# A change to a kernel

A Trainium2 kernel in raw Bass. Each change is traced through the code before it is run; then its result is given, and at the end why.

## The inputs

From the reference program:

~~~python
D_MODEL = 1024
BATCH = 1
SEQ = 512
DEPTH = 1
HGRN_HEADS = 4
HGRN_DK = 128
HGRN_DV = 128
HGRN_WIDTH = HGRN_HEADS * HGRN_DV
HGRN_CHUNK = 64
ATT_HEADS = 8
ATT_DH = 64
ATT_WIDTH = ATT_HEADS * ATT_DH
IDX_HEADS = 8
IDX_DIM = 64
TOPK_MAX = 256
Q_BLOCK = 128
N_BUCKETS = 32
MAX_DISTANCE = 128
MIX_WIDTH = HGRN_WIDTH + ATT_WIDTH
FFN_HIDDEN = -(-8 * D_MODEL // (3 * 256)) * 256
EPS = 1e-6
PROJ_SIZES = (HGRN_HEADS * HGRN_DK,
              HGRN_HEADS * HGRN_DK,
              HGRN_WIDTH,
              HGRN_WIDTH,
              ATT_WIDTH,
              ATT_WIDTH,
              ATT_WIDTH,
              IDX_HEADS * IDX_DIM,
              IDX_DIM,
              IDX_HEADS)
PROJ_TOTAL = sum(PROJ_SIZES)
PROJ_SPLITS = tuple(int(v) for v in np.cumsum(PROJ_SIZES)[:-1])
kernel_name = "hymba_hgrn2_dsa_sandwich_block"
_drawn_inputs = setup_inputs
def setup_inputs(seed: int = 0) -> dict:
    key = jax.random.key(seed)
    ks = jax.random.split(key, 14)
    f32 = jnp.float32
    n = lambda k, shape, s: jax.random.normal(k, shape, f32) * s
    return {
        "x": n(ks[0], (BATCH, SEQ, D_MODEL), 1.0),
        "w_in": n(ks[1], (DEPTH, D_MODEL, PROJ_TOTAL), D_MODEL ** -0.5),
        "lb_logits": n(ks[2], (DEPTH + 1, HGRN_HEADS * HGRN_DK), 0.5),
        "hgrn_gnorm": 1.0 + n(ks[3], (DEPTH, HGRN_DV), 0.1),
        "rel_bias": n(ks[4], (N_BUCKETS, ATT_HEADS), 0.5),
        "w_o": n(ks[5], (DEPTH, MIX_WIDTH, D_MODEL), MIX_WIDTH ** -0.5),
        "norm_pre_mix": 1.0 + n(ks[6], (DEPTH, D_MODEL), 0.1),
        "norm_post_mix": 1.0 + n(ks[7], (DEPTH, D_MODEL), 0.1),
        "norm_pre_ffn": 1.0 + n(ks[8], (DEPTH, D_MODEL), 0.1),
        "norm_post_ffn": 1.0 + n(ks[9], (DEPTH, D_MODEL), 0.1),
        "w_gate": n(ks[10], (DEPTH, D_MODEL, FFN_HIDDEN), D_MODEL ** -0.5),
        "w_up": n(ks[11], (DEPTH, D_MODEL, FFN_HIDDEN), D_MODEL ** -0.5),
        "w_down": n(ks[12], (DEPTH, FFN_HIDDEN, D_MODEL), FFN_HIDDEN ** -0.5),
    }
def setup_inputs(seed=0):
    import zlib
    import numpy as np
    out = dict(_drawn_inputs(seed))
    spreads = {}
    factors = {}
    for name, (base, spread) in spreads.items():
        noise = np.random.default_rng([zlib.crc32(name.encode()), seed]).standard_normal(out[name].shape)
        drawn = base * np.exp(spread * noise) if base else spread * noise
        out[name] = __import__('jax').numpy.asarray(drawn.astype(out[name].dtype))
    for name, factor in factors.items():
        out[name] = (out[name] * factor).astype(out[name].dtype)
    return out
~~~

## The kernel

This version passes the check below. Parts that the changes do not touch are left out, as marked.

~~~python
from contextlib import ExitStack
import numpy as np
import concourse.bass as bass
from concourse import mybir
P = 128
F32 = mybir.dt.float32
F32R = mybir.dt.float32r
U32 = mybir.dt.uint32
ALU = mybir.AluOpType
ACT = mybir.ActivationFunctionType
HEADS_A, DK = 4, 128
HEADS_B, DH = 8, 64
# ... lines 13 to 25 left out
def hymba_layer(nc, x, w_in, lb_logits, hgrn_gnorm, rel_bias, w_o, norm_pre_mix, norm_post_mix,
                norm_pre_ffn, norm_post_ffn, w_gate, w_up, w_down, onehot, out):
    _, S, D = x.shape
    F = w_gate.shape[2]
    TB = S // P
    KT = D // P
    FT = F // P
# ... lines 33 to 35 left out
    CH = KT * 256
# ... lines 37 to 43 left out
    SEG = {"f": W, "q": 0, "i": 2 * W, "g": 3 * W, "aq": 4 * W, "ak": 5 * W, "av": 6 * W, "iq": 7 * W}
# ... lines 45 to 48 left out
    J_FF = len(chunks)
    for c in range(FT // 2):
        chunks += [("gate", c), ("up", c)]
    J_DN = len(chunks)
    chunks += [("down", c) for c in range(FT // 2)]
    NCH = len(chunks)
# ... lines 55 to 70 left out
    UNITS = TB * HEADS_B
    DOTS = (TB - 1) * HEADS_B
    TURN_LAG, PV_LAG = 3, 5
    unit_order = [(0, h) for h in range(HEADS_B - 2)] + [(1, h) for h in range(5)] + [(0, HEADS_B - 2), (0, HEADS_B - 1)]
    unit_order += [(1, h) for h in range(5, HEADS_B)] + [(b, h) for b in range(2, TB) for h in range(HEADS_B)]
# ... lines 76 to 81 stand in the diff
        def sb(name, shape, dt=F32):
            return ctx.enter_context(nc.sbuf_tensor(name, shape, dt))
        def sem(name):
            return ctx.enter_context(nc.semaphore(name))
# ... lines 86 to 91 stand in the diff
        N1, N2 = FT * 2 * S, 7936
        low = ExitStack()
        A1 = low.enter_context(nc.sbuf_tensor("A1", [P, N1], F32))
        low.close()
        with ExitStack() as low:
            low.enter_context(nc.sbuf_tensor("A1_front", [P, 6144], F32))
            QK = low.enter_context(nc.sbuf_tensor("QK", [P, 3, HEADS_B, S], F32R))
# ... lines 99 to 105 stand in the diff
        mirror = sb("mirror", [P, P])
        M0 = sb("M0", [P, P])
        iw = sb("iw", [P, TB, HEADS_B])
        ss = sb("ss", [P, 40])
        ms = sb("ms", [P, 40])
        rstd = sb("rstd", [P, 40])
        mhalf = sb("mhalf", [P, 16])
        lbt = sb("lbt", [P, 2, HEADS_A])
        lbw = sb("lbw", [P, 6, HEADS_A])
        gn = sb("gn", [P, 1])
        eB = sb("eB", [P, HEADS_A, TB])
# ... lines 117 to 121 left out
        def a1(o, n):
            return A1[:, o:o + n]
        QS, QX, KS = QK[:, 0], QK[:, 1], QK[:, 2]
# ... lines 125 to 141 left out
        yb = [a1(2048, 512), a1(2560, 512)]
        scr = [a1(6144 + 1024 * i, 1024) for i in range(TB)]
        qT, kT = A2[:, 0:2048], A2[:, 2048:4096]
        x2 = A2[:, 0:4096].rearrange("p (t d) -> p t d", t=TB)
        bT = A2[:, 4096:6144]
        DECAY = {1: bT}
        at = 2048
        for z in LEVELS[1:]:
            DECAY[z] = a1(at, 2048 // z)
            at += 2048 // z
        DECAY[P] = eB[:, :, :].rearrange("p h c -> p (h c)")
# ... lines 153 to 163 stand in the diff
        s_gin = sem("gain_in_landed")
        s_ones = sem("row_of_ones")
        s_gps0 = sem("gain_in_psum")
        s_small = sem("small_landed")
        s_raw = [sem(f"raw_landed{i}") for i in range(2)]
# ... lines 169 to 173 left out
        s_lo = sem("w_lo_ready")
# ... lines 175 to 187 left out
        s_hlo = sem("hT_lo_ready")
# ... lines 189 to 238 left out
        s_yla = sem("recurrent_yT_lo_ready")
        s_yhi = sem("attention_yT_hi_ready")
        s_ylo = sem("attention_yT_lo_ready")
        s_mid = sem("x_and_gains_landed")
        s_wo = sem("mix_out_psum")
# ... lines 244 to 252 stand in the diff
        s_out = sem("out_stored")
        def hb(t, h):
            return t[:, h * S:(h + 1) * S]
        def block_done(i):
            if not 0 <= i - PV_LAG < UNITS:
# ... lines 258 to 271 left out
        def evacuated(eng, g):
            eng.wait_ge(s_ev[g % 4], g // 4 + 1)
# ... lines 274 to 279 left out
        def turned_to_sbuf(eng, u, copy):
            n = (unit_order[u][0] + 1) * P
            eng.wait_ge(s_ptp, u + 1)
            if u >= 2:
                eng.wait_ge(s_pv, u - 1)
            copy(PT[u % 2][:, 0:n], PS[:, 2 + u % 2, 0:n]).then_inc(s_pts[u % 2], 1)
        def used(eng, j):
            if j < J_WO:
                eng.wait_ge(s_proj, sum(g[0] <= j for g in groups))
            elif j < J_FF:
                eng.wait_ge(*((s_wo, TB) if j >= J_FF - 2 else (s_rows, j - J_WO + 1)))
            elif j < J_DN:
                eng.wait_ge(s_gu, 2 * (j - J_FF + 1))
            else:
                eng.wait_ge(s_rows, KT // 2 - 2 + j - J_DN + 1)
        def raw_src(j):
            kind, c = chunks[j]
            if kind == "ikw":
                return wi[:, 8 * W:8 * W + IKW].rearrange("(k p) n -> p k n", p=P)
            if kind in ("wo", "down"):
                src = wo if kind == "wo" else wd
                return src[c * 2 * P:(c + 1) * 2 * P, :].rearrange("(k p) n -> p k n", p=P)
            if kind in ("i", "av"):
                return wi[c * 4 * P:(c + 1) * 4 * P, SEG[kind]:SEG[kind] + W].rearrange("(k p) n -> p k n", p=P)
            src = {"gate": wg, "up": wu}.get(kind, wi)
            lo = c * 256 + SEG.get(kind, 0)
            return src[:, lo:lo + 256].rearrange("(k p) n -> p k n", p=P)
# ... lines 307 to 309 left out
        def raw_view(j):
            if j == J_IKW:
                return raw_ikw.rearrange("p (k n) -> p k n", k=KT)
            return view(raw[:, ring_of(j) % 2, :], j)
        def raw_landed(eng, j):
            if j == J_IKW:
# ... lines 316 to 334 stand in the diff
                return t[:, 0:KT * IKW].rearrange("p (k n) -> p k n", k=KT)
            return t.rearrange("p (k n) -> p k n", k={"wo": 2, "down": 2, "i": KT // 2, "av": KT // 2}.get(kind, KT))
        def upper(t, z, c=None):
            return t.rearrange("p (n u z) -> p n u z", u=2, z=z)
        def chunks_of(t, e):
# ... lines 340 to 344 left out
        def early(l):
            return Z[l % 2][:, 1024:2048]
# ... lines 347 to 350 left out
        ctx.enter_context(nc.allow_non_contiguous_dma(reason="lower bounds and group gains go one per partition"))
        block = ctx.enter_context(nc.Block())
        @block.sync
        def _(sp):
            for t in range(TB):
                if t == 2:
                    sp.dma_start(raw_view(0)[:, 0:4, :], raw_src(0)[:, 0:4, :]).then_inc(s_raw_half, 16)
                sp.dma_start(xin[:, t, :], x_d[t * P:(t + 1) * P, :]).then_inc(s_x[t], 16)
            sp.dma_start(raw_view(0)[:, 4:8, :], raw_src(0)[:, 4:8, :]).then_inc(s_raw[0], 16)
            sp.dma_start(lbt[:, :, :], lb_logits.rearrange("r (h p) -> p r h", p=P)).then_inc(s_small, 16)
            sp.dma_start(gn[:, :], hgrn_gnorm.rearrange("a p -> p a")).then_inc(s_small, 16)
# ... lines 362 to 374 stand in the diff
                    sp.wait_ge(s_fin, 2 * t + half + 1)
                    sp.dma_start(out_d[t * P:(t + 1) * P, c], x2[:, t, c]).then_inc(s_out, 16)
            sp.wait_ge(s_out, 16 * 2 * TB)
        @block.gpsimd
        def _(pool):
            n_chain = [0]
            def link(ins):
                n_chain[0] += 1
                ins.then_inc(s_pool, 1)
                pool.wait_ge(s_pool, n_chain[0])
# ... lines 385 to 397 left out
            pool.tensor_tensor(w_split(0)[1][:, 0:4, :], raw_view(0)[:, 0:4, :], w_split(0)[0][:, 0:4, :].bitcast(F32),
                               ALU.subtract).then_inc(s_lo_half, 1)
# ... lines 400 to 417 left out
            pool.dma_start(gscr, grow[:, S - NEAR:S + P].unsqueeze(1).to_broadcast([HEADS_B, P, NEAR + P])).then_inc(s_gst, 16)
# ... lines 419 to 426 left out
            for i, z in enumerate(LEVELS):
                halves = DECAY[z].rearrange("p (n u) -> p n u", u=2)
                pool.tensor_tensor(DECAY[2 * z].unsqueeze(2), halves[:, :, 0:1], halves[:, :, 1:2], ALU.mult).then_inc(s_T, 1)
# ... lines 430 to 455 left out
            for u in range(UNITS):
# ... lines 457 to 464 left out
                M = M0[:, :] if b == 0 else SC[b]
                pool.tensor_tensor(BM[u % 3][:, 0:n], M, Bh[:, h, (TB - 1 - b) * P:S], ALU.subtract).then_inc(s_bm, 1)
            pool.wait_ge(s_bm, UNITS)
            for t in range(TB):
                pool.dma_start(x2[:, t, :], x_d[t * P:(t + 1) * P, :]).then_inc(s_mid, 16)
            for k in range(TB):
                pool.wait_ge(s_ss, norm("mix", k))
# ... lines 472 to 477 stand in the diff
                inv_of(12 + t)
        @block.scalar
        def _(act):
            def split(j):
                raw_landed(act, j)
                slot_free(act, j)
                act.activation(w_split(j)[0], raw_view(j), ACT.Copy).then_inc(s_hi, 1)
            def turn_hi(n, banks, t):
                act.wait_ge(s_hps, n + 1)
                act.activation(hT_hi[:, :, t * P:(t + 1) * P],
                               PS[:, banks:banks + 2, :].rearrange("p a (k t) -> p (a k) t", t=P),
                               ACT.Copy).then_inc(s_hhi, 1)
            act.dma_start(gain_row, norm_pre_mix).then_inc(s_gin, 16)
            def square_in(t):
# ... lines 492 to 494 left out
                act.activation(ya[:, 0:D], xin[:, t, :], ACT.Square, accum_out=ss[:, t:t + 1]).then_inc(s_sq, 1)
                act.wait_ge(s_sq, t + 1)
                act.activation(ms[:, t:t + 1], ss[:, t:t + 1], ACT.Copy, scale=1.0 / D, bias=EPS).then_inc(s_ss, 1)
            def split_first_rest():
                raw_landed(act, 0)
                act.activation(w_split(0)[0][:, 4:8, :], raw_view(0)[:, 4:8, :], ACT.Copy).then_inc(s_hi, 1)
# ... lines 501 to 512 left out
            act.activation(g_sb[:, S:S + P], PS[0:HEADS_B, 7, 0:P], ACT.Copy).then_inc(s_gsb, 1)
# ... lines 514 to 517 left out
            def evac(g, heads=(0, 1)):
# ... lines 519 to 523 left out
                if kind in ("iq", "aq"):
                    if kind == "aq":
                        act.wait_ge(s_o, TB)
                    for e in range(2):
                        scale = -DH ** -0.5 if kind == "aq" else 1.0
                        act.activation(QS[0:DH, 2 * h + e, :], ps[e * DH:(e + 1) * DH, :], ACT.Copy, scale=scale)
                        act.activation(QX[DH:P, 2 * h + e, :], ps[e * DH:(e + 1) * DH, :], ACT.Copy,
                                       scale=scale).then_inc(s_sth, 1)
                elif kind == "ak":
                    for e in heads:
                        act.activation(KS[0:DH, 2 * h + e, :], ps[e * DH:(e + 1) * DH, :], ACT.Copy).then_inc(s_sth, 1)
                elif kind == "ikw":
                    act.wait_ge(s_hx, TB)
                    act.activation(KS[0:DH, 0, :], ps[0:DH, :], ACT.Copy)
                    act.activation(iwT[DH:IKW, :], ps[DH:IKW, :], ACT.Copy).then_inc(s_sth, 2)
                elif kind == "f":
                    if g == first_group["f"]:
                        act.wait_ge(s_grow, 16)
                    act.activation(hb(kT, h), ps, ACT.Sigmoid).then_inc(done, 1)
                elif kind in ("q", "g"):
                    act.activation(hb(qT if kind == "q" else gT, h), ps, ACT.Sigmoid).then_inc(s_sig, 1)
                elif kind == "i":
                    if c == 1:
                        even, odd = (first_group["i"] + 2 * m) % 4, (first_group["i"] + 2 * m + 1) % 4
                        act.activation(V[:, 2 * m * W:(2 * m + 1) * W], PS[:, even, :], ACT.Copy).then_inc(s_ev[even], 1)
                        act.activation(Vn[:, m, :], PS[:, odd, :], ACT.Copy).then_inc(s_ev[odd], 1)
# ... lines 550 to 591 left out
            for g, (j, kind, c, m) in enumerate(groups):
# ... lines 593 to 617 left out
                if g == G_OFF:
                    for i in range(len(PAIRS)):
                        act.wait_ge(s_off, i + 1)
                        act.activation(So[:, i, :], PS[:, 4 + i % 4, :], ACT.Copy).then_inc(s_ofs, 1)
                if g in (G_YNORM + 1, G_YNORM + 2):
                    act.wait_ge(s_rs, norm("hgrn", 0))
                    for i in range(8 * (g - G_YNORM - 1), 8 * (g - G_YNORM)):
                        o = act.activation(ya[:, i * DK:(i + 1) * DK], ya[:, i * DK:(i + 1) * DK], ACT.Copy,
                                           scale=rstd[:, 16 + i:17 + i])
# ... lines 627 to 644 left out
            def mean_square(out, src, col):
                if n_squares[0]:
                    act.wait_ge(s_sqm, n_squares[0])
                act.activation(out, src, ACT.Square, accum_out=ss[:, col:col + 1]).then_inc(s_sqm, 1)
                n_squares[0] += 1
                act.wait_ge(s_sqm, n_squares[0])
                act.activation(ms[:, col:col + 1], ss[:, col:col + 1], ACT.Copy, scale=1.0 / D, bias=EPS).then_inc(s_ss, 1)
# ... lines 652 to 654 left out
            def square_x2(k):
                act.wait_ge(s_x2, k + 1)
                mean_square(junk_mid, x2[:, k, :], 8 + k)
# ... lines 658 to 662 left out
            turn_hi(TB, 0, 0)
            turn_hi(TB + 1, 2, 1)
            square_x2(2)
            square_mix(3)
            split(J_FF + 1)
# ... lines 668 to 694 stand in the diff
                    act.activation(ms[:, 32:33], ss[:, 32:33], ACT.Copy, scale=1.0 / D, bias=EPS).then_inc(s_sqh, 1)
                else:
                    act.activation(ms[:, 12 + t:13 + t], ss[:, 33:34], ACT.Identity, scale=1.0 / D,
                                   bias=ms[:, 32:33]).then_inc(s_ss, 1)
        @block.vector
        def _(dve):
            n_chain = [0]
            def link(ins):
                n_chain[0] += 1
                ins.then_inc(s_dve, 1)
                dve.wait_ge(s_dve, n_chain[0])
            def split(j):
                dve.wait_ge(s_hi, j + 1)
                hi, lo = w_split(j)
                dve.tensor_tensor(lo, raw_view(j), hi.bitcast(F32), ALU.subtract).then_inc(s_lo, 1)
            def turn_lo(n, banks, t):
                dve.wait_ge(s_hhi, n + 1)
                dve.tensor_tensor(hT_lo[:, :, t * P:(t + 1) * P],
                                  PS[:, banks:banks + 2, :].rearrange("p a (k t) -> p (a k) t", t=P),
                                  hT_hi[:, :, t * P:(t + 1) * P].bitcast(F32), ALU.subtract).then_inc(s_hlo, 1)
            def scale_in(t):
                dve.wait_ge(s_rs, norm("in", t))
                dve.scalar_tensor_tensor(out=xin[:, t, :], in0=xin[:, t, :], scalar=rstd[:, t:t + 1], in1=gain_in,
                                         op0=ALU.mult, op1=ALU.mult).then_inc(s_hx, 1)
            def split_first_half_hi():
                dve.wait_ge(s_raw_half, 16)
                dve.tensor_copy(w_split(0)[0][:, 0:4, :], raw_view(0)[:, 0:4, :]).then_inc(s_hi_half, 1)
            def split_first_rest_lo():
                dve.wait_ge(s_hi, 1)
                hi, lo = w_split(0)
                dve.tensor_tensor(lo[:, 4:8, :], raw_view(0)[:, 4:8, :], hi[:, 4:8, :].bitcast(F32),
                                  ALU.subtract).then_inc(s_lo, 1)
# ... lines 727 to 752 left out
            def silu_mul(g):
# ... lines 754 to 757 left out
                dve.tensor_tensor(dst, PS[:, g % 4, :], dst, ALU.mult).then_inc(s_ev[g % 4], 1)
            def topk_round(r):
# ... lines 760 to 764 left out
                if k == 15:
                    dve.tensor_scalar(SC[b], SC[b], 0.5 * (FUTURE + TAKEN), CLOSED, ALU.is_gt,
                                      ALU.mult).then_inc(s_mask, 1)
# ... lines 768 to 797 left out
            def diagonal():
                dve.wait_ge(s_const, 3)
                for c in range(TB):
                    dve.wait_ge(s_lvl, c + 1)
                    own = (ident, mirror)[c % 2]
# ... lines 803 to 813 left out
            def stack_lo(g, heads=(0, 1)):
# ... lines 815 to 818 left out
                scale = -DH ** -0.5 if kind == "aq" else 1.0
                for e in heads[:1] if kind == "ikw" else heads:
                    dve.wait_ge(s_sth, before + (2 if kind == "ikw" else e + 1))
                    p, i = ps[e * DH:(e + 1) * DH, :], 0 if kind == "ikw" else 2 * h + e
                    if kind in ("iq", "aq"):
                        hi = (QX[DH:P, i, :] if e else QS[0:DH, i, :]).bitcast(F32)
                        outs = (QS[DH:P, i, :], QX[0:DH, i, :])
                    else:
                        hi, outs = KS[0:DH, i, :].bitcast(F32), (KS[DH:P, i, :],)
# ... lines 828 to 899 left out
            for g, (j, kind, _, m) in enumerate(groups):
# ... lines 901 to 910 left out
                for u in indexer_beside(g):
                    b, h = u // 8 + 1, u % 8
                    n = (b + 1) * P
                    if u == 0:
                        dve.wait_ge(s_iwp, 1)
                        dve.tensor_scalar(iw[:, :, :], PS[:, 6, 0:TB * HEADS_B].rearrange("p (t h) -> p t h", t=TB),
                                          HEADS_B ** -0.5 * DH ** -0.5, None, ALU.mult).then_inc(s_iws, 1)
# ... lines 918 to 971 left out
            def add_mix(k):
# ... lines 973 to 976 left out
                dve.scalar_tensor_tensor(out=x2[:, k, :], in0=scr[k], scalar=rstd[:, 4 + k:5 + k],
                                         in1=x2[:, k, :], op0=ALU.mult, op1=ALU.add).then_inc(s_x2, 1)
            def norm_x2(k):
                dve.wait_ge(s_rs, norm("ffn", k))
                dve.wait_ge(s_x2, k + 1)
                dve.scalar_tensor_tensor(out=scr[k], in0=x2[:, k, :], scalar=rstd[:, 8 + k:9 + k],
                                         in1=gain_mid[:, 1, :], op0=ALU.mult, op1=ALU.mult).then_inc(s_hx, 1)
# ... lines 984 to 989 left out
            turn_lo(TB + 1, 2, 1)
            norm_x2(2)
            add_mix(3)
            split(J_FF + 1)
# ... lines 994 to 1022 stand in the diff
                                           ALU.mult))
                else:
                    for half in range(2):
                        c = slice(half * 512, (half + 1) * 512)
                        dve.wait_ge(s_sqh, 2 * half + 1)
                        link(dve.tensor_tensor(o[:, c], PS[:, 2 * t + half, :], gain_out[:, c], ALU.mult))
                dve.wait_ge(s_rs, norm("out", t))
                for half in range(2):
                    c = slice(half * 512, (half + 1) * 512)
                    dve.scalar_tensor_tensor(out=x2[:, t, c], in0=o[:, c], scalar=rstd[:, 12 + t:13 + t],
                                             in1=x2[:, t, c], op0=ALU.mult, op1=ALU.add).then_inc(s_fin, 1)
        @block.tensor
        def _(pe):
# ... lines 1036 to 1039 left out
            def feature_group(w, m, M, bank, lo, hi, done, beside=None):
                for k in range(KT):
                    o = passes(k, [x[:, k, m * M:(m + 1) * M] for x in w],
                               [hT[:, k, lo:hi] for hT in (hT_hi, hT_lo)], PS[0:M, bank, lo:hi],
                               k == 0, k == KT - 1)
                    if k == KT - 1 and done is not None:
                        o.then_inc(done, 1)
                    if beside:
                        beside(k)
            def beside(g):
                if len(indexer_beside(g)):
                    return lambda k: indexer_dot(g, k)
                if g in BESIDE:
                    k0, units = BESIDE[g]
                    return lambda k: attend(units[k - k0]) if 0 <= k - k0 < len(units) else None
                return None
            def project(g):
                j, kind, c, m = groups[g]
                pe.wait_ge(s_lo, j + 1)
                w = w_split(j)
                if kind in ("i", "av"):
                    for t in (2 * m, 2 * m + 1):
                        first = first_group[kind] + t
# ... lines 1063 to 1169 left out
            first_hi, first_lo = w_split(0)
# ... lines 1171 to 1273 left out
            for c in range(KT // 2 - 2):
                pe.wait_ge(s_lo, J_WO + c + 1)
# ... lines 1276 to 1287 left out
            pe.wait_ge(s_lo, J_FF)
# ... lines 1289 to 1301 left out
            pe.wait_ge(s_hlo, TB + 2)
            pe.wait_ge(s_lo, J_FF + 1)
            for m in range(2):
                feature_group(w_split(J_FF), m, P, m, 0, S // 2, None)
            pe.wait_ge(s_hx, TB + 3)
            turn(scr[2], 4)
            pe.wait_ge(s_lo, J_FF + 2)
            for m in range(2):
                if m == 1:
                    pe.wait_ge(s_hx, TB + 4)
# ... lines 1312 to 1340 stand in the diff
            row_block(J_DN + C_LAST, 2 * C_LAST, ff_parts, 2, False, True).then_inc(s_dn, 1)
            t = TB - 1
            for half in range(2):
                for k in range(2 * C_LAST - 2, 2 * C_LAST + 2):
                    w = w_split(J_DN + k // 2)
                    o = passes(k, [x[:, t * P:(t + 1) * P] for x in ff_parts(k)],
                               [x[:, k % 2, half * 512:(half + 1) * 512] for x in w],
                               PS[:, 2 * t + half, :], False, k == 2 * C_LAST + 1)
# ... lines 1349 to 1375 left out
~~~

## The check

Each version is built for the chip and then run in the instruction-level simulator with its race detector on. The run must end, and the outputs must be finite and agree with the reference within bounds. A version can fail by a data race, a semaphore race, a deadlock, NaN or inf, wrong values, a read of memory that it has not written, or a refusal by the build. The simulator fills memory that was never written with NaN and refuses most reads of bytes that still belong to an earlier tile.

## Change 1, to the kernel above

~~~diff
--- before.py
+++ after.py
@@ -76,6 +76,10 @@
     LAST_KEYS = unit_order.index((0, HEADS_B - 2))
     BESIDE = {len(groups) - 2: (4, range(4)), len(groups) - 1: (3, range(4, 9))}
     COPY_FIRST = (LAST_KEYS - 2, LAST_KEYS)
+    SB = [j for j in range(J_FF + 4, J_DN)]
+    NS = len(SB)
+    S_HI = CH + 3 * 512
+    S_BANKS = ((4, 5, 6), (1, 2, 3))
     Y_A_AT = {23 + 2 * h: h for h in range(HEADS_A)}
     TURN_BANK = (4, 6, 4, 2)
     with ExitStack() as ctx:
@@ -86,6 +90,10 @@
         PS = ctx.enter_context(nc.psum_tensor("PS", [P, 8, 512], F32))
         hT_hi = sb("hT_hi", [P, KT, S], F32R)
         hT_lo = sb("hT_lo", [P, KT, S], F32R)
+        with ExitStack() as low:
+            W_f = low.enter_context(nc.sbuf_tensor("W_f", [P, 6, CH], F32))
+        with ExitStack() as low:
+            W_r = low.enter_context(nc.sbuf_tensor("W_r", [P, 6, CH], F32R))
         raw = sb("raw", [P, 2, CH])
         w_hi = sb("w_hi", [P, 2, CH], F32R)
         w_lo = sb("w_lo", [P, 2, CH], F32R)
@@ -99,7 +107,11 @@
         with ExitStack() as low:
             low.enter_context(nc.sbuf_tensor("A1_most", [P, 18432], F32))
             w_x = low.enter_context(nc.sbuf_tensor("w_x", [P, 2, CH], F32R))
-        ff = sb("ff", [P, FT, 2, S], F32R)
+        ff_lo = sb("ff_lo", [P, FT, S], F32R)
+        s_w = sb("s_w", [P, 2 * S_HI], F32R)
+        s_t = sb("s_t", [P, 4, 1024], F32R)
+        with ExitStack() as low:
+            A2_r = low.enter_context(nc.sbuf_tensor("A2_r", [P, N2], F32R))
         A2 = sb("A2", [P, N2])
         ident = sb("ident", [P, P])
         lmask = sb("lmask", [P, len(LEVELS), 2, 64])
@@ -153,11 +165,22 @@
         oh_sb, tab, g_sb = A2[0:N_BUCKETS, 4096:4736], A2[0:N_BUCKETS, 4736:4744], A2[0:HEADS_B, 4768:5408]
         gain_mid = A2[:, 4096:6144].rearrange("p (a d) -> p a d", a=2)
         sig = [A2[:, 4096:4608], A2[:, 4608:5120]]
-        fraw = [A2[:, 5120:5632], A2[:, 5632:6144]]
+        mixed, shared = A2[:, 5120:5632], A2[:, 5632:5888]
+        fraw = [a1(f * S, S) for f in range(FT)]
+        xsum = a1(4096, 2048).rearrange("p (k t) -> p k t", k=KT)
         SC = {1: A2[:, 6144:6400], 2: A2[:, 6400:6784], 3: A2[:, 6784:7296]}
         gain_out = A2[:, 6144:7168]
         raw_ikw = A2[:, 7296:7296 + KT * IKW]
         Bh = A2[:, 0:4096].rearrange("p (h c) -> p h c", h=HEADS_B)
+        T_HI = {1: s_t[:, 0, :], 2: s_t[:, 1, :], 3: w_lo[:, 1, 0:1024], 4: A2_r[:, 5888:6912]}
+        T_LO = {1: s_t[:, 2, :], 2: s_t[:, 3, :], 3: w_lo[:, 1, 1024:2048], 4: A2_r[:, 6912:7936]}
+        T_RAW = {1: a1(20480, 1024), 2: a1(21504, 1024), 3: a1(2048, 1024), 4: A2[:, 6912:7936]}
+        RING = (0, 1, 4)
+        SUMS = (3, 2)
+        FF_HI = [W_r[:, i, 0:1024] for i in SUMS]
+        FF_HI += [t[:, k:k + 2, :].rearrange("p k n -> p (k n)") for t in (hT_hi, hT_lo) for k in range(0, KT, 2)]
+        FF_HI += [w_lo[:, 1, 0:1024]]
+        fin = a1(18432, 4096).rearrange("p (s n) -> p s n", s=2)
         junk = a1(18432, 1024)
         junk_mid = a1(10240, 1024)
         s_x = [sem(f"x_landed{t}") for t in range(TB)]
@@ -244,9 +267,27 @@
         s_x2 = sem("x2_ready")
         s_gu = sem("gate_up_psum")
         s_fs = sem("gate_sigmoid")
+        s_si = sem("gate_silu")
         s_fr = sem("ff_raw_ready")
         s_fhi = sem("ff_hi_ready")
         s_flo = sem("ff_lo_ready")
+        s_xs = sem("early_rows_joined")
+        s_t4 = sem("row_sums_ready")
+        s_thi = sem("row_sums_hi")
+        s_tlo = sem("row_sums_lo")
+        s_raw3 = [sem(f"block_raw_landed{i}") for i in range(3)]
+        s_sum = sem("block_sums_ready")
+        s_wh = [sem("first_columns_hi"), sem("block_sums_hi"), sem("last_columns_hi")]
+        s_wl = [sem("first_columns_lo"), sem("block_sums_lo"), sem("last_columns_lo")]
+        s_prod = sem("block_products")
+        s_seed = sem("block_products_passed_on")
+        s_gu2 = sem("block_results")
+        s_p7 = sem("seventh_product_psum")
+        s_p7s = sem("seventh_product_sbuf")
+        s_cut = sem("last_columns_joined")
+        s_free = sem("block_results_taken")
+        s_dhi = sem("down_hi_ready")
+        s_dlo = sem("down_lo_ready")
         s_go = sem("gain_out_landed")
         s_dn = sem("down_psum")
         s_fin = sem("final_ready")
@@ -316,19 +357,50 @@
                 eng.wait_ge(s_ikw, 16)
             else:
                 eng.wait_ge(s_raw[ring_of(j) % 2], 16 * (ring_of(j) // 2 + 1))
-        W_SLOT = {J_FF - 1: 2, J_FF: 0, J_FF + 1: 1, J_FF + 2: 2}
+        W_SLOT = {J_FF - 1: 2, J_FF: 0, J_FF + 1: 1, J_FF + 2: 3, J_FF + 3: 0}
         def w_slot(j):
             return W_SLOT.get(j, j % 2)
         def slot_free(eng, j):
             before = [i for i in range(j) if w_slot(i) == w_slot(j)]
             if before:
                 used(eng, before[-1])
-            elif w_slot(j) == 2:
+            elif w_slot(j) >= 2:
                 eng.wait_ge(s_pv, UNITS)
         def w_split(j):
+            if j >= J_DN:
+                return down_split(j - J_DN)
             if w_slot(j) == 2:
                 return view(w_x[:, 0, :], j), view(w_x[:, 1, :], j)
+            if w_slot(j) == 3:
+                return view(s_w[:, 0:CH], j), view(s_w[:, CH:2 * CH], j)
             return view(w_hi[:, w_slot(j), :], j), view(w_lo[:, w_slot(j), :], j)
+        def ring3(n):
+            return W_f[:, RING[n % 3], :]
+        def ring3_lo(n):
+            return W_r[:, RING[n % 3], :]
+        def down_split(d):
+            n = NS + d
+            return (view(s_w[:, n % 2 * S_HI:n % 2 * S_HI + CH], J_DN + d),
+                    view(ring3_lo(n), J_DN + d))
+        def block_raw(n):
+            return ring3(n).rearrange("p (k c) -> p k c", k=KT)
+        def block_lo(n):
+            return ring3_lo(n).rearrange("p (k c) -> p k c", k=KT)
+        def block_hi(n):
+            return s_w[:, n % 2 * S_HI:n % 2 * S_HI + CH].rearrange("p (k c) -> p k c", k=KT)
+        def sums_raw(n):
+            return W_f[:, SUMS[n % 2], 0:1536].rearrange("p (i k c) -> p i k c", i=3, k=4)
+        def sums_lo_of(n):
+            return W_r[:, SUMS[n % 2], 0:1536].rearrange("p (i k c) -> p i k c", i=3, k=4)
+        def sums_hi(n):
+            return s_w[:, n % 2 * S_HI + CH:(n % 2 + 1) * S_HI].rearrange("p (i k c) -> p i k c", i=3, k=4)
+        def raw3_landed(eng, n):
+            eng.wait_ge(s_raw3[n % 3], 16 * (n // 3 + 1))
+        def results_of(n):
+            y, z, f = S_BANKS[n % 2]
+            return PS[:, y:z + 1, 0:256], PS[:, f, :].rearrange("p (t n) -> p t n", t=2)
+        def halves(t):
+            return t.rearrange("p (t n) -> p t n", t=2)
         def view(t, j):
             kind = chunks[j][0]
             if kind == "ikw":
@@ -362,13 +434,23 @@
             sp.dma_start(tab, rel_bias).then_inc(s_small, 16)
             sp.dma_start(oh_sb, onehot).then_inc(s_small, 16)
             sp.dma_start(far[:, :], rel_bias[N_BUCKETS - 1, :].partition_broadcast(P)).then_inc(s_far, 16)
-            for j in range(1, NCH):
+            for j in range(1, J_FF + 4):
                 if j == J_IKW:
                     sp.dma_start(raw_view(j), raw_src(j)).then_inc(s_ikw, 16)
                     continue
                 if ring_of(j) >= 2:
                     sp.wait_ge(s_lo, j - 2 if j - 2 <= J_IKW else j - 1)
                 sp.dma_start(raw_view(j), raw_src(j)).then_inc(s_raw[ring_of(j) % 2], 16)
+            for n, j in enumerate(range(J_FF + 4, NCH)):
+                if n < 2:
+                    sp.wait_ge(s_lo, j - 1)
+                elif n == 2:
+                    sp.wait_ge(s_gu, 8)
+                elif n < NS + 3:
+                    sp.wait_ge(s_gu2, 2 * (n - 2))
+                else:
+                    used(sp, j - 3)
+                sp.dma_start(view(ring3(n), j), raw_src(j)).then_inc(s_raw3[n % 3], 16)
             for t in range(TB):
                 for half in range(2):
                     c = slice(half * 512, (half + 1) * 512)
@@ -472,6 +554,10 @@
                 inv_of(4 + k)
                 pool.wait_ge(s_ss, norm("ffn", k))
                 inv_of(8 + k)
+            pool.wait_ge(s_hlo, TB + 2)
+            pool.tensor_tensor(xsum, hT_hi[:, :, 0:S // 2].bitcast(F32), hT_lo[:, :, 0:S // 2].bitcast(F32),
+                               ALU.add).then_inc(s_xs, 1)
+            pool.wait_ge(s_gu2, 2 * NS)
             pool.dma_start(gain_out, norm_post_ffn[0, :].partition_broadcast(P)).then_inc(s_go, 16)
             for t in range(TB):
                 pool.wait_ge(s_ss, norm("out", t))
@@ -668,27 +754,97 @@
             square_x2(3)
             turn_hi(TB + 2, 4, 2)
             turn_hi(TB + 3, 6, 3)
-            for i in range(FT // 2):
-                split(J_FF + 2 * i + 2)
-                for f in (2 * i, 2 * i + 1):
-                    act.wait_ge(s_gu, 2 * (f // 2) * 2 + (f % 2) + 1)
-                    if f >= 2:
-                        act.wait_ge(s_fr, f - 1)
-                    act.activation(sig[f % 2], PS[:, f % 2, :], ACT.Sigmoid).then_inc(s_fs, 1)
-                act.wait_ge(s_fr, 2 * i + 1)
-                act.activation(ff[:, 2 * i, 0, :], fraw[0], ACT.Copy).then_inc(s_fhi, 1)
-                split(J_FF + 2 * i + 3)
-                act.wait_ge(s_fr, 2 * i + 2)
-                act.activation(ff[:, 2 * i + 1, 0, :], fraw[1], ACT.Copy).then_inc(s_fhi, 1)
-            for j in range(J_DN + 2, NCH):
-                split(j)
+            def gate_sigmoid(f, bank):
+                act.wait_ge(s_gu, 2 * (f // 2) * 2 + (f % 2) + 1)
+                if f >= 2:
+                    act.wait_ge(s_fr, f - 1)
+                act.activation(sig[f % 2], PS[:, bank, :], ACT.Sigmoid).then_inc(s_fs, 1)
+            def first_hi(n):
+                raw3_landed(act, n)
+                act.activation(block_hi(n)[:, :, 0:P], block_raw(n)[:, :, 0:P], ACT.Copy).then_inc(s_wh[0], 1)
+            def sums_to_hi(n):
+                act.wait_ge(s_sum, 2 * n + 1)
+                act.activation(sums_hi(n), sums_raw(n), ACT.Copy).then_inc(s_wh[1], 1)
+            def last_hi(n):
+                act.wait_ge(s_sum, 2 * n + 2)
+                act.activation(block_hi(n)[:, :, P:2 * P], block_raw(n)[:, :, P:2 * P], ACT.Copy).then_inc(s_wh[2], 1)
+            def pass_on(n, step):
+                y, z, f = S_BANKS[n % 2]
+                to, of, scale = ((PS[:, f, 256:512], PS[:, y, 0:256], -1.0), (PS[:, f, 0:256], PS[:, f, 256:512], 1.0),
+                                 (PS[:, z, 0:256], PS[:, f, 256:512], -1.0))[step]
+                act.wait_ge(s_prod, 3 * n + step + 1)
+                act.activation(to, of, ACT.Copy, scale=scale).then_inc(s_seed, 1)
+            def down_hi(d):
+                raw3_landed(act, NS + d)
+                if d < 2:
+                    act.wait_ge(s_gu2, 2 * (NS + d - 1))
+                else:
+                    used(act, J_DN + d - 2)
+                act.activation(down_split(d)[0], view(ring3(NS + d), J_DN + d), ACT.Copy).then_inc(s_dhi, 1)
+            def ff_hi(c):
+                act.wait_ge(s_fr, 2 * c + 2)
+                if c < 2:
+                    act.wait_ge(s_prod, 3 * (NS + c - 1))
+                else:
+                    act.wait_ge(s_gu2, 2 * NS)
+                act.activation(FF_HI[c], a1(2 * c * S, 2 * S), ACT.Copy).then_inc(s_fhi, 1)
+            split(J_FF + 2)
+            gate_sigmoid(0, 0)
+            gate_sigmoid(1, 1)
+            split(J_FF + 3)
+            act.wait_ge(s_t4, 3)
+            act.activation(s_t[:, 0:2, :], a1(20480, 2048).rearrange("p (i n) -> p i n", i=2), ACT.Copy).then_inc(s_thi, 1)
+            act.activation(T_HI[4], T_RAW[4], ACT.Copy).then_inc(s_thi, 1)
+            act.wait_ge(s_gu, 4)
+            act.activation(T_HI[3], T_RAW[3], ACT.Copy).then_inc(s_thi, 1)
+            gate_sigmoid(2, S_BANKS[0][1])
+            gate_sigmoid(3, S_BANKS[0][2])
+            first_hi(0)
+            sums_to_hi(0)
+            last_hi(0)
+            for n in range(NS):
+                if n:
+                    pass_on(n - 1, 2)
+                if n + 1 < NS:
+                    first_hi(n + 1)
+                if n == 0:
+                    act.wait_ge(s_si, 4)
+                if n == 1:
+                    act.wait_ge(s_fr, 4)
+                pass_on(n, 0)
+                if n + 1 < NS:
+                    sums_to_hi(n + 1)
+                else:
+                    down_hi(0)
+                if n % 2:
+                    act.wait_ge(s_cut, n)
+                    act.wait_ge(s_gu2, 2 * n)
+                    if n > 1:
+                        act.wait_ge(s_fr, n + 3)
+                    act.activation(halves(sig[0]), results_of(n - 1)[0], ACT.Sigmoid).then_inc(s_fs, 1)
+                    act.activation(sig[1], mixed, ACT.Sigmoid).then_inc(s_fs, 1)
+                pass_on(n, 1)
+                if n + 1 < NS:
+                    if n:
+                        act.wait_ge(s_gu2, 2 * n)
+                    last_hi(n + 1)
+                else:
+                    ff_hi(0)
+                act.wait_ge(s_p7, n + 1)
+                if n:
+                    act.wait_ge(s_cut, n)
+                act.activation(shared, PS[:, S_BANKS[n % 2][0], 256:512], ACT.Copy).then_inc(s_p7s, 1)
+            pass_on(NS - 1, 2)
+            for d in range(1, FT // 2):
+                ff_hi(d)
+                down_hi(d)
             for t in range(TB - 1):
                 act.wait_ge(s_dn, t + 1)
-                mean_square(raw[:, t % 2, 0:D], PS[:, 2 * t:2 * t + 2, :].rearrange("p a n -> p (a n)"), 12 + t)
+                mean_square(fin[:, t % 2, 0:D], PS[:, 2 * t:2 * t + 2, :].rearrange("p a n -> p (a n)"), 12 + t)
             t = TB - 1
             for half in range(2):
                 act.wait_ge(s_dn, t + half + 1)
-                act.activation(raw[:, t % 2, half * 512:(half + 1) * 512], PS[:, 2 * t + half, :], ACT.Square,
+                act.activation(fin[:, t % 2, half * 512:(half + 1) * 512], PS[:, 2 * t + half, :], ACT.Square,
                                accum_out=ss[:, 32 + half:33 + half]).then_inc(s_sqh, 1)
                 act.wait_ge(s_sqh, 2 * half + 1)
                 if half == 0:
@@ -994,29 +1150,119 @@
             norm_x2(3)
             turn_lo(TB + 2, 4, 2)
             turn_lo(TB + 3, 6, 3)
-            def ff_mul(f):
+            def silu(f, bank):
                 dve.wait_ge(s_fs, f + 1)
-                link(dve.tensor_tensor(sig[f % 2], PS[:, f % 2, :], sig[f % 2], ALU.mult))
+                dve.tensor_tensor(sig[f % 2], PS[:, bank, :], sig[f % 2], ALU.mult).then_inc(s_si, 1)
+                dve.wait_ge(s_si, f + 1)
+            def ff_mul(f, bank):
                 dve.wait_ge(s_gu, 4 * (f // 2) + 2 + f % 2 + 1)
-                if f >= 2:
-                    dve.wait_ge(s_fhi, f - 1)
-                dve.tensor_tensor(fraw[f % 2], PS[:, 2 + f % 2, :], sig[f % 2], ALU.mult).then_inc(s_fr, 1)
-            def ff_lo(f):
-                dve.wait_ge(s_fhi, f + 1)
-                dve.tensor_tensor(ff[:, f, 1, :], fraw[f % 2], ff[:, f, 0, :].bitcast(F32),
-                                  ALU.subtract).then_inc(s_flo, 1)
-            for i in range(FT // 2):
-                split(J_FF + 2 * i + 2)
-                ff_mul(2 * i)
-                ff_lo(2 * i)
-                ff_mul(2 * i + 1)
-                split(J_FF + 2 * i + 3)
-                ff_lo(2 * i + 1)
-            for j in range(J_DN + 2, NCH):
-                split(j)
+                dve.tensor_tensor(fraw[f], PS[:, bank, :], sig[f % 2], ALU.mult).then_inc(s_fr, 1)
+            def tiles_of(t):
+                return t.rearrange("p (k t n) -> p t k n", k=4, t=2)
+            def late_rows(a):
+                return PS[:, 4 + a:8:2, :].rearrange("p t (k n) -> p t k n", n=P)
+            def early(a):
+                return xsum[:, 4 * a:4 * a + 4, :].rearrange("p k (t n) -> p t k n", t=2)
+            def row_sums():
+                r1, r2, r4 = [tiles_of(T_RAW[i]) for i in (1, 2, 4)]
+                dve.wait_ge(s_xs, 1)
+                link(dve.tensor_tensor(r1, late_rows(0), early(0), ALU.subtract))
+                dve.tensor_tensor(r2, late_rows(1), r1, ALU.subtract).then_inc(s_t4, 1)
+                dve.wait_ge(s_t4, 1)
+                dve.tensor_tensor(r4, early(1), r2, ALU.subtract).then_inc(s_t4, 1)
+                dve.tensor_tensor(tiles_of(T_RAW[3]), r2, early(0), ALU.subtract).then_inc(s_t4, 1)
+            def row_sums_lo(n, lo, of, hi):
+                dve.wait_ge(s_thi, n + 1)
+                dve.tensor_tensor(lo, of, hi.bitcast(F32), ALU.subtract).then_inc(s_tlo, 1)
+            def block_sums(n):
+                raw3_landed(dve, n)
+                if n >= 2:
+                    dve.wait_ge(s_prod, 3 * (n - 1))
+                else:
+                    dve.wait_ge(s_gu, 4 * n + 4)
+                w = block_raw(n)
+                corner = bass.AP(tensor=w.tensor, offset=w.offset, ap=[w.ap[0], [4 * 256 + P, 2], [256, 4], [1, P]])
+                own = sums_raw(n)
+                link(dve.tensor_tensor(own[:, 0:2], corner, w[:, 0:4, P:2 * P].unsqueeze(1).to_broadcast([P, 2, 4, P]),
+                                       ALU.add))
+                dve.tensor_tensor(own[:, 2], own[:, 1], w[:, 0:4, 0:P], ALU.add).then_inc(s_sum, 1)
+                dve.wait_ge(s_sum, 2 * n + 1)
+                dve.tensor_tensor(w[:, 0:4, P:2 * P], own[:, 2], w[:, 4:8, 0:P], ALU.add).then_inc(s_sum, 1)
+            def columns_lo(n, i):
+                dve.wait_ge(s_wh[2 if i else 0], n + 1)
+                c = slice(i * P, (i + 1) * P)
+                dve.tensor_tensor(block_lo(n)[:, :, c], block_raw(n)[:, :, c], block_hi(n)[:, :, c].bitcast(F32),
+                                  ALU.subtract).then_inc(s_wl[2 if i else 0], 1)
+            def sums_lo(n):
+                dve.wait_ge(s_wh[1], n + 1)
+                dve.tensor_tensor(sums_lo_of(n), sums_raw(n), sums_hi(n).bitcast(F32), ALU.subtract).then_inc(s_wl[1], 1)
+            def cut(n):
+                dve.wait_ge(s_gu2, 2 * n + 1)
+                dve.wait_ge(s_p7s, n + 1)
+                dve.tensor_tensor(halves(mixed), results_of(n)[1], shared.unsqueeze(1).to_broadcast([P, 2, 256]),
+                                  ALU.subtract).then_inc(s_cut, 1)
+                dve.wait_ge(s_cut, n + 1)
+            def take(n):
+                first = results_of(n)[0]
+                if n % 2 == 0:
+                    dve.wait_ge(s_fs, n + 5)
+                    link(dve.tensor_tensor(halves(sig[0]), first, halves(sig[0]), ALU.mult))
+                    dve.wait_ge(s_fs, n + 6)
+                    dve.tensor_tensor(sig[1], mixed, sig[1], ALU.mult).then_inc(s_free, 1)
+                    dve.wait_ge(s_free, n // 2 + 1)
+                else:
+                    dve.wait_ge(s_gu2, 2 * n + 2)
+                    dve.tensor_tensor(halves(fraw[n + 3]), first, halves(sig[0]), ALU.mult).then_inc(s_fr, 1)
+                    dve.tensor_tensor(fraw[n + 4], mixed, sig[1], ALU.mult).then_inc(s_fr, 1)
+            def down_lo(d):
+                dve.wait_ge(s_dhi, d + 1)
+                hi, lo = down_split(d)
+                dve.tensor_tensor(lo, view(ring3(NS + d), J_DN + d), hi.bitcast(F32), ALU.subtract).then_inc(s_dlo, 1)
+            def ff_lo_pair(c):
+                dve.wait_ge(s_fhi, c + 1)
+                lo = ff_lo[:, 2 * c:2 * c + 2, :].rearrange("p f n -> p (f n)")
+                dve.tensor_tensor(lo, a1(2 * c * S, 2 * S), FF_HI[c].bitcast(F32), ALU.subtract).then_inc(s_flo, 1)
+            split(J_FF + 2)
+            row_sums()
+            silu(0, 0)
+            ff_mul(0, 2)
+            silu(1, 1)
+            ff_mul(1, 3)
+            row_sums_lo(0, s_t[:, 2:4, :], a1(20480, 2048).rearrange("p (i n) -> p i n", i=2), s_t[:, 0:2, :])
+            row_sums_lo(1, T_LO[4], T_RAW[4], T_HI[4])
+            split(J_FF + 3)
+            row_sums_lo(2, T_LO[3], T_RAW[3], T_HI[3])
+            block_sums(0)
+            silu(2, S_BANKS[0][1])
+            silu(3, S_BANKS[0][2])
+            columns_lo(0, 0)
+            sums_lo(0)
+            columns_lo(0, 1)
+            ff_mul(2, S_BANKS[1][1])
+            ff_mul(3, S_BANKS[1][2])
+            for n in range(NS):
+                if n + 1 < NS:
+                    block_sums(n + 1)
+                    columns_lo(n + 1, 0)
+                if n:
+                    cut(n - 1)
+                if n + 1 < NS:
+                    sums_lo(n + 1)
+                if n:
+                    take(n - 1)
+                if n + 1 < NS:
+                    columns_lo(n + 1, 1)
+                else:
+                    down_lo(0)
+                    ff_lo_pair(0)
+            cut(NS - 1)
+            take(NS - 1)
+            for d in range(1, FT // 2):
+                ff_lo_pair(d)
+                down_lo(d)
             dve.wait_ge(s_go, 16)
             for t in range(TB):
-                o = raw[:, t % 2, D:2 * D]
+                o = fin[:, t % 2, D:2 * D]
                 if t < TB - 1:
                     dve.wait_ge(s_ss, norm("out", t))
                     link(dve.tensor_tensor(o, PS[:, 2 * t:2 * t + 2, :].rearrange("p a n -> p (a n)"), gain_out,
@@ -1312,29 +1558,83 @@
                     turn(scr[3], 6)
                 feature_group(w_split(J_FF + 1), m, P, 2 + m, 0, S // 2, None)
             pe.wait_ge(s_hlo, 2 * TB)
-            for j in range(J_FF, J_DN):
-                c, up = divmod(j - J_FF, 2)
+            GATE_UP_BANKS = {J_FF: (0, 1), J_FF + 1: (2, 3), J_FF + 2: S_BANKS[0][1:], J_FF + 3: S_BANKS[1][1:]}
+            for j in range(J_FF, J_FF + 4):
                 pe.wait_ge(s_lo, j + 1)
                 for m in range(2):
-                    if c >= 1:
-                        pe.wait_ge(s_fr, 2 * (c - 1) + m + 1)
-                    feature_group(w_split(j), m, P, 2 * up + m, S // 2 if c == 0 else 0, S, s_gu)
+                    if j == J_FF + 2:
+                        pe.wait_ge(s_t4, 3)
+                    elif j == J_FF + 3:
+                        pe.wait_ge(s_fr, m + 1)
+                    feature_group(w_split(j), m, P, GATE_UP_BANKS[j][m], S // 2 if j < J_FF + 2 else 0, S, s_gu)
+            def block_product(n, i, fresh=False):
+                y, z, f = S_BANKS[n % 2]
+                out = {1: PS[:, y, 0:256], 2: PS[:, y, 0:256], 3: PS[:, z, 0:256], 4: PS[:, f, 0:256],
+                       5: PS[:, f, 256:512], 6: PS[:, f, 256:512], 7: PS[:, y, 256:512]}[i]
+                if i in (5, 6, 7):
+                    own = (7, 5, 6).index(i)
+                    hi, lo = sums_hi(n)[:, own], sums_lo_of(n)[:, own]
+                else:
+                    k0, c = {1: (0, slice(0, P)), 2: (4, slice(0, P)), 3: (0, slice(P, 2 * P)), 4: (4, slice(P, 2 * P))}[i]
+                    hi, lo = block_hi(n)[:, k0:k0 + 4, c], block_lo(n)[:, k0:k0 + 4, c]
+                if i in (1, 2, 3):
+                    k0, t = {1: (0, 0), 2: (4, 0), 3: (4, 256)}[i]
+                    xs = [x[:, k0:k0 + 4, t:t + 256] for x in (hT_hi, hT_lo)]
+                else:
+                    at = {4: 4, 5: 1, 6: 2, 7: 3}[i]
+                    xs = [x[at].rearrange("p (k t) -> p k t", k=4) for x in (T_HI, T_LO)]
+                for k in range(4):
+                    for p, (a, b) in enumerate(((0, 1), (1, 0), (0, 0))):
+                        o = pe.matmul(out, (hi, lo)[a][:, k, :], xs[b][:, k, :], start=(fresh and k == 0 and p == 0),
+                                      stop=(k == 3 and p == 2), skip_group_check=True)
+                return o
+            pe.wait_ge(s_tlo, 3)
+            for n in range(NS):
+                pe.wait_ge(s_wl[0], n + 1)
+                if n >= 2 and n % 2 == 0:
+                    pe.wait_ge(s_free, n // 2)
+                elif n >= 2:
+                    pe.wait_ge(s_fr, n + 2)
+                block_product(n, 1, True).then_inc(s_prod, 1)
+                if n:
+                    pe.wait_ge(s_wl[2], n)
+                    pe.wait_ge(s_seed, 3 * n)
+                    block_product(n - 1, 4).then_inc(s_gu2, 1)
+                    block_product(n - 1, 3).then_inc(s_gu2, 1)
+                pe.wait_ge(s_wl[1], n + 1)
+                if n == 0:
+                    block_product(n, 7).then_inc(s_p7, 1)
+                pe.wait_ge(s_seed, 3 * n + 1)
+                block_product(n, 6).then_inc(s_prod, 1)
+                block_product(n, 2)
+                if n:
+                    block_product(n, 7).then_inc(s_p7, 1)
+                pe.wait_ge(s_seed, 3 * n + 2)
+                block_product(n, 5).then_inc(s_prod, 1)
             def ff_parts(k):
-                return ff[:, k, 0, :], ff[:, k, 1, :]
+                hi = FF_HI[k // 2].rearrange("p (f n) -> p f n", f=2)[:, k % 2, :]
+                return hi, ff_lo[:, k, :]
             C_LAST = FT // 2 - 1
             for c in range(C_LAST - 1):
-                pe.wait_ge(s_lo, J_DN + c + 1)
-                pe.wait_ge(s_flo, 2 * c + 2)
-                for t in (2, 3, 0, 1) if c == 0 else range(TB):
-                    if c == 0 and t == 0:
-                        pe.wait_ge(s_fr, FT)
+                pe.wait_ge(s_dlo, c + 1)
+                pe.wait_ge(s_flo, c + 1)
+                for t in (3, 2, 0, 1) if c == 0 else range(TB):
+                    if c == 0 and t == 3:
+                        pe.wait_ge(s_free, NS // 2)
+                    elif c == 0 and t == 2:
+                        pe.wait_ge(s_wl[2], NS)
+                        pe.wait_ge(s_seed, 3 * NS)
+                        block_product(NS - 1, 4).then_inc(s_gu2, 1)
+                        block_product(NS - 1, 3).then_inc(s_gu2, 1)
+                    elif c == 0 and t == 0:
+                        pe.wait_ge(s_fr, FT - 1)
                     o = row_block(J_DN + c, 2 * c, ff_parts, t, c == 0, False)
                 o.then_inc(s_rows, 1)
-            pe.wait_ge(s_flo, FT)
-            pe.wait_ge(s_lo, J_DN + C_LAST)
+            pe.wait_ge(s_flo, FT // 2)
+            pe.wait_ge(s_dlo, C_LAST)
             for t in range(2):
                 row_block(J_DN + C_LAST - 1, 2 * C_LAST - 2, ff_parts, t, False, False)
-            pe.wait_ge(s_lo, J_DN + C_LAST + 1)
+            pe.wait_ge(s_dlo, C_LAST + 1)
             for t in range(2):
                 row_block(J_DN + C_LAST, 2 * C_LAST, ff_parts, t, False, True).then_inc(s_dn, 1)
             row_block(J_DN + C_LAST - 1, 2 * C_LAST - 2, ff_parts, 2, False, False)
~~~

### Trace

1. The diff, hunk by hunk.
 - Constants: `SB`, `NS`, `S_HI`, `S_BANKS`.
 - SBUF: `W_f`/`W_r` alias raw, w_hi and w_lo. `ff` becomes `ff_lo`, `s_w`, `s_t`. `A2_r` aliases A2.
 - Views: `mixed`, `shared`, `fraw`, `xsum`, `T_*`, `FF_HI`, `fin`. About twenty semaphores are new.
 - Slots and helpers: `W_SLOT`, ring of three, block hi/lo/sums views.
 - Sync: loads from `J_FF + 4` go through the ring.
 - Pool: `xsum`, and a later `gain_out` load.
 - ACT, DVE and PE: 18 up/gate blocks run as seven products each, on banks (4,5,6) and (1,2,3). The down phase is rebuilt.

2. Sizes. FFN_HIDDEN = 2816, so FT = 22, NS = 18, CH = 2048, S_HI = 3584. `ff_lo` 11264 + `s_w` 7168 + `s_t` 4096 = 22528 floats, exactly the old `ff`. The six CH slots equal raw + w_hi + w_lo. Space does not grow.

3. Does the algebra hold? `corner` takes W[0:4, first] = A11 and, at 1024+128, A22. The sums are A11+A21, A22+A21, plus A11, plus A12. Rows: r1 = B12−B11, r2 = B22−r1, r4 = B21−r2, r3 = r2−B11 = B22−B12. Bank y left collects p1+p2 = C11. Bank f right gets −p1+p6+p5, z gets its negation plus p3 = C12, and f left gets −p1+p6+p4. Subtracting p7 gives C21 and C22. The values are right.

4. Accumulation onto values that ACT wrote needs set written-bits. The Trainium skill's PSUM page says that engines other than TensorE leave the bits alone. Banks 5,6 and 2,3 were wholly written by `feature_group` for J_FF+2 and J_FF+3 over 0:S, so their bits are set. `fresh` clears only bank y, where p7 then overwrites and later passes add. This closes.

5. Aliases. `fraw` is A1[0:11264], the bytes of `ff_lo`, so `ff_lo_pair` works in place after `s_fhi`. `T_RAW[1]`, `[2]` are `s_t[:, 2:4]`, also in place. `s_w` serves J_FF+2 in floats 0..4095; `first_hi(0)` follows `gate_sigmoid(3)`, which waits `s_gu` 6, so that slot is finished. `T_HI[4]` overlaps gain_mid, last read in `norm_x2(3)` before `s_t4` 3. Where `xsum` lands relative to earlier A1 users depends partly on left-out lines 125-141.

6. Ring loads. n = 0 waits `s_lo` J_FF+3 (raw slot 0, chunk J_FF+2); n = 1 waits J_FF+4; n = 2 takes w_lo[0] after `s_gu` 8, the end of J_FF+3. n = 3 waits `s_gu2` 2, block 0 complete; n = 20 waits 36, block 17. n = 28 waits for down chunk 7, and `s_rows` reaches chunk 8. The ring is ordered.

7. Can the three engines block one another? Trip n = 2 on PE needs `s_free` 1 from `take(0)`. That needs `s_fs` 6 from ACT trip 1, which needs `s_cut` 1 and `s_gu2` 2, both available from PE trip 1. `sums_lo(2)` needs `s_wh[1]` 3, issued on ACT before its sigmoid. In trip 17, `down_hi(0)` needs `s_gu2` 34, met by PE trip 17; `take(16)` then brings `s_free` to 9 for down tile 3. `take(17)` brings `s_fr` to 22. No cycle appears.

8. Reuse of `sig`, `mixed`, `shared`. ACT trip 3 waits `s_fr` 6, the end of `take(1)`. `shared` is rewritten only after `s_cut` n. `s_sum`, `s_wh` and `s_wl` are numbered per block consistently. Sums slots wait `s_prod` 3(n−1), after p5 of block n−2. These hold.

9. Banks at n ≥ 1. PE runs p1(n), then products 4 and 3 of block n−1 in the other bank set, then waits `s_seed` 3n+1, so ACT's read of bank y is over before p2 and p7 write there. `s_p7` comes after both p2 and p7, so the `shared` read of bank y is free of PE writes. `cut` reads f while p3 writes z. All apart.

10. Banks at n = 0, the exceptional trip. PE has `block_product(n, 1, True).then_inc(s_prod, 1)`, then `pe.wait_ge(s_wl[1], n + 1)`, then `if n == 0: block_product(n, 7).then_inc(s_p7, 1)`, and only afterwards `pe.wait_ge(s_seed, 3 * n + 1)`. p7 writes `PS[:, 4, 256:512]`. ACT's `pass_on(0, 0)` waits `s_si` 4 and `s_prod` 1 and reads `PS[:, 4, 0:256]`. Is there an edge between p7 and that read? `s_wl[1]` comes from DVE's `sums_lo(0)`, which waits for ACT's `sums_to_hi(0)`, earlier than `pass_on(0, 0)`. ACT's wait on `s_p7` comes after that read. Neither direction is ordered. The bytes are disjoint, but bank 4 and all quadrants are shared.

11. A second pair in that trip: ACT reads `PS[:, 4, 256:512]` into `shared` after `s_p7` 1 and `s_prod` 2 (p6). PE issues p2 into bank 4 right after p6, with no wait for that read. At n = 0 `s_p7` does not cover p2, unlike later trips.

12. Can these meet in time? By p1, PE has just run J_FF+3's 48 matmuls, so `s_wl[1]` and ACT's earlier copies can already be done. The end of p1 then releases both p7 and `pass_on(0, 0)`. The Trainium skill's PSUM page says that two engines on one bank and quadrant collide even at different columns, and that hardware does not arbitrate.

13. Down phase. Tile 3 waits `s_free` 9 (bank 6); tile 2 follows the last products; tile 0 waits `s_fr` 21 (bank 1). `down_hi` and `FF_HI` reuse wait for the right products. `gain_out` waits `s_gu2` 36. `fin` follows all products using `s_t`.

14. Weighing. The algebra, counters and reuse close. What remains is bank 4 in the first block: PE's p7 beside ACT's seed read, then PE's p2 beside ACT's `shared` read, with nothing ordering either pair. The bytes themselves are disjoint, so a pass stays possible if the detector compares bytes alone. The forecast is a PSUM bank conflict, met first at p7 of block 0.

Verdict before the run: it fails with a data race (chance of passing: 46 in 100).

### Result

The version failed with a data race.

~~~text
PsumBankConflict: PSUM bank conflict (core 0): Activation READ(PS) and the earlier PE WRITE(PS) both use PSUM bank 4, partitions 0-31, and nothing orders them: the earlier instruction is PE instruction #1877 and engine Activation is only synchronized with PE instructions through #1865.
Prior Instruction I-4952 :  PE Matmult out=[dt.float32@PS_set+2304:[[4096, 128], [1, 256]]] in=[dt.float32r@w_lo_set+2816:[[4096, 128], [1, 256]], dt.float32r@s_w_set+2432:[[7168, 128], [1, 128]]] start_tensor_calc=False stop_tensor_calc=True tile_size=(128, 128) tile_position=(0, 0)  update:S[seventh_product_psum]++1
Current Instruction I-1015 : ACT Activation wait:S[block_products]>=1 out=[dt.float32@PS_set+3328:[[4096, 128], [1, 256]]] in=[dt.float32@PS_set+2048:[[4096, 128], [1, 256]], 0, -1, 0] func=ActivationFunctionType.Copy  update:S[block_products_passed_on]++1
~~~

## Trying a fix

Step 10 found it: PE #1877 is block 0's early product 7, I-1015 is `pass_on(0, 0)`, bank 4; ACT reaches only #1865, product 1. Issuing product 7 after product 2 in block 0 also cures step 11's pair, which an added wait before product 7 would leave.

~~~diff
--- before.py
+++ after.py
@@ -1603,11 +1603,8 @@
                     block_product(n - 1, 3).then_inc(s_gu2, 1)
                 pe.wait_ge(s_wl[1], n + 1)
-                if n == 0:
-                    block_product(n, 7).then_inc(s_p7, 1)
                 pe.wait_ge(s_seed, 3 * n + 1)
                 block_product(n, 6).then_inc(s_prod, 1)
                 block_product(n, 2)
-                if n:
-                    block_product(n, 7).then_inc(s_p7, 1)
+                block_product(n, 7).then_inc(s_p7, 1)
                 pe.wait_ge(s_seed, 3 * n + 2)
                 block_product(n, 5).then_inc(s_prod, 1)
~~~

In every block `s_seed` now orders the first seed read before products 2 and 7, and `s_p7` orders both before the read into `shared`. The count of `s_p7` stays one per block, and neither product 6 nor `pass_on(0, 1)` needs product 7, so no wait cycle arises. Written-bits and sums are unchanged. The risk left is a second fault hidden later, in the down phase or in the aliases of left-out views. Chance of passing: 83 in 100.

The patched version failed with a data race.

~~~text
RaceCondition: Single-core race (core 0)
WRITE(W_r) without proper synchronization with prior op READ(W_f) which is DVE instruction #421, but this WRITE is only synchronized with DVE instructions through #420.
Prior Instruction I-2304 : DVE TensorTensor wait:S[block_sums_ready]>=3 out=[dt.float32@W_f_set+2176:[[12288, 128], [256, 4], [1, 128]]] in=[dt.float32@W_f_set+5120:[[12288, 128], [1, 512]], dt.float32@W_f_set+3072:[[12288, 128], [256, 4], [1, 128]]] op=AluOpType.add  update:S[block_sums_ready]++1
Current Instruction I-2306 : DVE TensorTensor wait:S[first_columns_hi]>=2 out=[dt.float32r@W_r_set+2048:[[12288, 128], [256, 8], [1, 128]]] in=[dt.float32@W_f_set+2048:[[12288, 128], [256, 8], [1, 128]], dt.float32@s_w_set+3584:[[7168, 128], [256, 8], [1, 128]]] op=AluOpType.subtract  update:S[first_columns_lo]++1
~~~

### A second try, on top of the first

The bank conflict is gone; another fault that it hid now shows. I-2304, DVE #421, is `block_sums(1)`'s last add. It reads `w[:, 4:8, 0:P]` at 3072, while DVE's last wait, `s_sum` 3, covers only #420. I-2306, `columns_lo(1, 0)`, writes those bytes in place through `W_r` and waits only for `s_wh[0]` 2, from `first_hi(1)`, which is not ordered after #421. Block 0 escapes because the `s_si` waits in `silu` intervene. A wait for `s_sum` 2n+2 inside `block_sums` covers all later blocks. The same slip stands in `take`: `take(15)` reads `mixed` with no wait behind it. Earlier odd blocks are covered by the `link` in the next `block_sums`, but `cut(16)` has none before it, and PE needs only `s_fr` 19. The wait for `s_fr` n+5 mends that.

~~~diff
--- before.py
+++ after.py
@@ -1189,4 +1189,5 @@
                 dve.wait_ge(s_sum, 2 * n + 1)
                 dve.tensor_tensor(w[:, 0:4, P:2 * P], own[:, 2], w[:, 4:8, 0:P], ALU.add).then_inc(s_sum, 1)
+                dve.wait_ge(s_sum, 2 * n + 2)
             def columns_lo(n, i):
                 dve.wait_ge(s_wh[2 if i else 0], n + 1)
@@ -1215,4 +1216,5 @@
                     dve.tensor_tensor(halves(fraw[n + 3]), first, halves(sig[0]), ALU.mult).then_inc(s_fr, 1)
                     dve.tensor_tensor(fraw[n + 4], mixed, sig[1], ALU.mult).then_inc(s_fr, 1)
+                    dve.wait_ge(s_fr, n + 5)
             def down_lo(d):
                 dve.wait_ge(s_dhi, d + 1)
~~~

Both new waits are for counts that DVE's own last instruction brings: two `s_sum` increments per block, and `s_fr` at 4 plus two per odd block, which is n+5. They can neither block nor change a value. Each later in-place write or rewrite of `mixed` then follows the earlier read. The run got only as far as block 1, so the down phase and some of the left-out aliases remain untried. Chance of passing: 77 in 100.

The patched version passed the check.

The pass confirms the product order and the `s_sum` wait. It covers the simulator, not a chip. The patch cures both reported faults. It gives up the early product 7 of block 0, which could run ahead of `s_seed` 1. The `s_fr` wait was never run alone, so its need rests on the code; the only rewrite of `mixed` that needs it is the one in `cut(16)`. The printed lines show no other place to mend.

## Why change 1 failed

Two engines must be kept apart by PSUM bank and quadrant, disjoint columns included; so says the Trainium skill's PSUM page. Before the change, `s_gu` and `s_fr` handed each gate bank over whole. On a chip nothing holds the accesses apart: an overlap gives `PSUM_COLLISION` and mostly wrong data for the reader. The second fault's rule is the check's: a DVE write over bytes that an earlier DVE instruction reads needs a wait.

The trace in hindsight. Step 10 decided the first result, with the same instruction pair, bank and missing edge. The message settles step 14's doubt: the detector compares banks, not only bytes.

No step looked at DVE against itself, where the second fault lay. Step 5 approves in-place work, but only for `ff_lo_pair` and the row sums, and never asks whether `columns_lo(n, 0)` may overwrite columns that `block_sums(n)` still reads. Step 8 claims more than the waits show with "These hold": nothing but DVE queue order put `take(15)`'s read of `mixed` before `cut(16)`. For the odd blocks before it, the `link` in a later `block_sums` gives the order. Step 14's "reuse close" inherits both gaps.

Step 11's second pair is real in the failing code. The patched version lacks it, since `s_p7` 1 there also covers product 2. Step 12's 48 matmuls rest on the left-out `passes`, and step 5 leaves earlier users of `xsum`'s bytes to left-out lines.

To carry over. When a first loop trip issues a PSUM matmul earlier than the other trips do, check its whole bank, in the quadrants that it writes, against every ACT or DVE access that an already issued increment releases, even where the columns differ. For each write over bytes that an earlier instruction of the same engine reads, in place or not, also look for a wait that covers that read.
